# A change to a kernel

A Trainium2 kernel in Tile for eight cores. Each change is traced through the code before it is run; then its result is given, and at the end why.

## The inputs

From the reference program:

~~~python
D_MODEL = 2048
BATCH = 1
SEQ = 256
DEPTH = 1
MIX_WIDTH = D_MODEL
ATTN_WIDTH = MIX_WIDTH // 2
N_ATTN_HEADS = 8
HEAD_DIM = ATTN_WIDTH // N_ATTN_HEADS
ROT_DIM = HEAD_DIM // 4
ROPE_THETA = 500000.0
MOBA_BLOCK = 256
MOBA_TOPK = 3
Q_CHUNK = 32
REC_WIDTH = MIX_WIDTH - ATTN_WIDTH
N_REC_BLOCKS = 16
REC_BLOCK_DIM = REC_WIDTH // N_REC_BLOCKS
CONV_WIDTH = 4
RGLRU_C = 8.0
IN_COLS = 3 * ATTN_WIDTH + 2 * REC_WIDTH
D_FF = ((8 * D_MODEL // 3 + 127) // 128) * 128
FFN_HALF = 0.5
EPS = 1e-6
kernel_name = "macaron_moba_rglru_hybrid_layer"
_drawn_inputs = setup_float32
def setup_float32(seed: int = 0) -> dict:
    key = jax.random.key(0)
    ks = jax.random.split(key, 32)
    f32 = jnp.float32
    L = DEPTH
    def nrm(k, shape, scale):
        return jax.random.normal(k, shape, f32) * scale
    def gain(k, n):
        return 1.0 + 0.05 * jax.random.normal(k, (L, n), f32)
    a0 = jax.random.uniform(ks[13], (L, REC_WIDTH), f32, 0.9, 0.999)
    return {
        "x": nrm(ks[0], (BATCH, SEQ, D_MODEL), 1.0),
        "ffn1_pre_g": gain(ks[1], D_MODEL),
        "ffn1_w_gate_up": nrm(ks[2], (L, D_MODEL, 2 * D_FF), D_MODEL ** -0.5),
        "ffn1_w_down": nrm(ks[3], (L, D_FF, D_MODEL), D_FF ** -0.5),
        "ffn1_post_g": gain(ks[4], D_MODEL),
        "mix_pre_g": gain(ks[5], D_MODEL),
        "w_in": nrm(ks[6], (L, D_MODEL, IN_COLS), D_MODEL ** -0.5),
        "conv_w": nrm(ks[7], (L, CONV_WIDTH, REC_WIDTH), CONV_WIDTH ** -0.5),
        "conv_b": nrm(ks[8], (L, REC_WIDTH), 0.01),
        "rg_w_a": nrm(ks[9], (L, N_REC_BLOCKS, REC_BLOCK_DIM, REC_BLOCK_DIM), REC_BLOCK_DIM ** -0.5),
        "rg_b_a": nrm(ks[10], (L, REC_WIDTH), 0.01),
        "rg_w_x": nrm(ks[11], (L, N_REC_BLOCKS, REC_BLOCK_DIM, REC_BLOCK_DIM), REC_BLOCK_DIM ** -0.5),
        "rg_b_x": nrm(ks[12], (L, REC_WIDTH), 0.01),
        "rg_lambda": jnp.log(a0) - jnp.log1p(-a0),
        "attn_out_g": gain(ks[14], ATTN_WIDTH),
        "rec_out_g": gain(ks[15], REC_WIDTH),
        "w_out": nrm(ks[16], (L, MIX_WIDTH, D_MODEL), MIX_WIDTH ** -0.5),
        "mix_post_g": gain(ks[17], D_MODEL),
        "ffn2_pre_g": gain(ks[18], D_MODEL),
        "ffn2_w_gate_up": nrm(ks[19], (L, D_MODEL, 2 * D_FF), D_MODEL ** -0.5),
        "ffn2_w_down": nrm(ks[20], (L, D_FF, D_MODEL), D_FF ** -0.5),
        "ffn2_post_g": gain(ks[21], D_MODEL),
    }
def setup_float32(seed=0):
    import zlib
    import numpy as np
    out = dict(_drawn_inputs(seed))
    spreads = {}
    factors = {'conv_b': 3.109, 'rg_b_a': 42.243, 'rg_b_x': 26.089, 'ffn2_post_g': 3.493}
    for name, (base, spread) in spreads.items():
        noise = np.random.default_rng([zlib.crc32(name.encode()), seed]).standard_normal(out[name].shape)
        drawn = base * np.exp(spread * noise) if base else spread * noise
        out[name] = __import__('jax').numpy.asarray(drawn.astype(out[name].dtype))
    for name, factor in factors.items():
        out[name] = (out[name] * factor).astype(out[name].dtype)
    return out
def setup_inputs():
    return {k: jnp.asarray(v).astype(jnp.bfloat16) for k, v in setup_float32(0).items()}
~~~

## The kernel

This version passes the check below.

~~~python
import numpy as np
import ml_dtypes
from contextlib import ExitStack
import concourse.bass as bass
from concourse import mybir
C8 = ("core_a", "core_b", "hbm")
BF = mybir.dt.bfloat16
F32 = mybir.dt.float32
I32 = mybir.dt.int32
ACT = mybir.ActivationFunctionType
ALU = mybir.AluOpType
AX = mybir.AxisListType
ENG = mybir.EngineType
EPS = 1e-6
GROUPS = [list(range(8))]
def input_shard_spec():
    return {
        "ffn1_w_down": (None, C8, None),
        "ffn2_w_down": (None, C8, None),
        "w_out": (None, None, C8),
        "conv_w": (None, None, C8),
        "conv_b": (None, C8),
        "rg_w_a": (None, C8, None, None),
        "rg_b_a": (None, C8),
        "rg_w_x": (None, C8, None, None),
        "rg_b_x": (None, C8),
        "rg_lambda": (None, C8),
        "attn_out_g": (None, C8),
        "rec_out_g": (None, C8),
    }
def _consts():
    cb = np.zeros((128, 576), np.float32)
    cb[:, 0:128] = 1.0 / 2048
    q = np.arange(128)
    cb[:, 128:256] = np.where(q[None, :] > q[:, None], -1e30, 0.0)
    for m in range(16):
        cb[m + 16, 256 + m] = -1.0
        cb[m, 256 + 16 + m] = 1.0
    for p in range(128):
        cb[p, 288 + p % 16] = 1.0
        cb[p, 304 + 8 * (p % 16) + 7] = 1.0
    for c in range(8):
        cb[c, 440 + c:568:8] = 1.0
    cb[:, 570] = 1.0 / 1024
    cs = np.zeros((32, 512), np.float32)
    inv = 500000.0 ** (-np.arange(0, 32, 2, dtype=np.float32) / np.float32(32))
    ang = np.arange(256, dtype=np.float32)[None, :] * inv.astype(np.float32)[:, None]
    cs[:, 0:256] = np.concatenate([np.cos(ang), np.cos(ang)], 0)
    cs[:, 256:512] = np.concatenate([np.sin(ang), np.sin(ang)], 0)
    t = np.arange(128) // 8
    ct = ((t[:, None] == t[None, :]) / 2048.0).astype(np.float32)
    return cb.astype(ml_dtypes.bfloat16), cs, ct
def kernel(tc, ins, outs):
    nc = tc.nc
    V, S, T, G, Y = nc.vector, nc.scalar, nc.tensor, nc.gpsimd, nc.sync
    pid = nc.sync.partition_id()
    cb_np, cs_np, ct_np = _consts()
    cb_d = nc.inline_tensor(cb_np, name="cbf16")
    cs_d = nc.inline_tensor(cs_np, name="cossin")
    ct_d = nc.inline_tensor(ct_np, name="ctok")
    with ExitStack() as es:
        es.enter_context(tc.manual_schedule(engines={ENG.PE, ENG.Activation, ENG.DVE, ENG.Pool}))
        wp = es.enter_context(tc.sbuf_pool(name="wts", bufs=1))
        cp = es.enter_context(tc.sbuf_pool(name="cst", bufs=1))
        ap = es.enter_context(tc.sbuf_pool(name="act", bufs=1))
        sp = es.enter_context(tc.sbuf_pool(name="scr", bufs=2))
        pp = es.enter_context(tc.psum_pool(name="ps", bufs=1))
        ep = tc.alloc_tile_pool(name="early", bufs=1)
        def bank(tag, dt=F32):
            return pp.tile([128, 512 if dt == F32 else 1024], dt, tag=tag, bufs=3, name="bk" + tag)
        def sbank(dt=F32):
            return pp.tile([128, 512 if dt == F32 else 1024], dt, tag="s", bufs=2, name="sbk")
        dmas = []
        def wload(out, in_, depth=3):
            d = Y.dma_start(out, in_)
            if len(dmas) >= depth:
                tc.add_manual_dep(
                    d.ins, dmas[-depth].ins.name,
                    mybir.DependencyInfo(mybir.DependencyClass.Sync, mybir.DependencyReason.DATA),
                    reason="few loads in flight",
                )
            dmas.append(d)
            return d
        def lnexp_tables():
            S.add_instruction(mybir.InstLoadActFuncSet(name=nc.get_next_instruction_name(), ins=[], outs=[], act_func_set_id=6))
        vec = lambda n: ins[n].rearrange("o (k p) -> (o k) p", p=128)
        lnexp_tables()
        ident = cp.tile([128, 128], BF, name="ident")
        G.memset(ident[:], 0.0)
        G.affine_select(ident[:], ident[:], pattern=[[-1, 128]], compare_op=ALU.not_equal, fill=1.0, base=0, channel_multiplier=1)
        warm = ep.tile([128, 512], BF, name="warm")
        V.memset(warm[:], 0.0)
        epst = cp.tile([128, 1], F32, name="epst")
        V.memset(epst[:], EPS)
        dumt = cp.tile([128, 1], F32, name="dumt")
        onef = cp.tile([128, 128], F32, name="onef")
        V.memset(onef[:], 1.0)
        def touch(f):
            S.activation(dumt[:], epst[:], f)
        xt = [ep.tile([128, 2048], BF, tag="xt", bufs=2, name="xt") for h in range(2)]
        x0 = ins["x"][0]
        vg = cp.tile([16, 128], BF, name="vg1")
        Y.dma_start(xt[0][:, 0:1024], x0[0:128, 0:1024])
        Y.dma_start(vg[:], vec("ffn1_pre_g"))
        Y.dma_start(xt[0][:, 1024:2048], x0[0:128, 1024:2048])
        GU = {1: [], 2: []}
        def load_gu(n, k):
            W = ins[f"ffn{n}_w_gate_up"][0].rearrange("(k p) (t c) -> p k t c", p=128, t=2)
            w = wp.tile([128, 2, 688], BF, tag="wgu", bufs=16, name="wgu")
            wload(w[:], W[:, k, :, bass.ds(pid * 688, 688)])
            GU[n].append(w)
        wd = [wp.tile([128, 5, 512], BF, name=f"wd{c}") for c in range(4)]
        wdt = wp.tile([48, 2048], BF, name="wdt")
        def load_d(n):
            W = ins[f"ffn{n}_w_down"][0]
            wload(wdt[:], W[640:688, :])
            for c in range(4):
                for j0, j1 in ((0, 3), (3, 5)):
                    wload(wd[c][:, j0:j1], W[128 * j0:128 * j1, 512 * c:512 * c + 512].rearrange("(j p) f -> p j f", p=128))
        load_gu(1, 0)
        load_gu(1, 1)
        wload(xt[1][:], x0[128:256, :])
        for k in range(2, 16):
            load_gu(1, k)
        load_d(1)
        win = [wp.tile([128, 16, 128], BF, name=f"win{s}") for s in range(5)]
        WI = ins["w_in"][0].rearrange("(k p) (s c) -> p k s c", p=128, s=5)
        xo = cp.tile([32, 2048], BF, name="xo")
        for i, s in enumerate((3, 0, 1, 4, 2)):
            for b in range(4):
                wload(win[s][:, 4 * b:4 * b + 4], WI[:, 4 * b:4 * b + 4, s, bass.ds(pid * 128, 128)], 4)
            if i == 0:
                for h in range(2):
                    wload(xo[16 * h:16 * h + 16, :], x0[bass.ds(pid * 16 + 128 * h, 16), :], 4)
        wout = wp.tile([128, 16, 256], BF, name="wout")
        WO = ins["w_out"][0].rearrange("(k p) c -> p k c", p=128)
        for b in range(4):
            wload(wout[:, 4 * b:4 * b + 4], WO[:, 4 * b:4 * b + 4])
        cb = cp.tile([128, 576], BF, name="cb")
        cs = cp.tile([32, 512], F32, name="cs")
        ct = cp.tile([128, 128], F32, name="ct")
        par = cp.tile([128, 128], BF, name="par")
        G.memset(par[:], 0.0)
        wab = cp.tile([128, 2, 128], BF, name="wab")
        G.memset(wab[:], 0.0)
        for i, n in enumerate(["ffn1_post_g", "mix_pre_g", "mix_post_g", "ffn2_pre_g"]):
            G.dma_start(par[16 * i:16 * i + 16, :], vec(n))
        G.dma_start(par[80:84, :], ins["conv_w"][0])
        for i, n in enumerate(["conv_b", "rg_b_a", "rg_b_x", "rg_lambda", "attn_out_g", "rec_out_g"]):
            G.dma_start(par[84 + i:85 + i, :], ins[n][:, :])
        G.dma_start(cb[:], cb_d[:, :])
        for i, n in enumerate(["rg_w_a", "rg_w_x"]):
            for b in range(2):
                G.dma_start(wab[64 * b:64 * b + 64, i, 64 * b:64 * b + 64], ins[n][0, b])
        G.dma_start(cs[:], cs_d[:, :])
        G.dma_start(ct[:], ct_d[:, :])
        gf8 = cp.tile([8, 256], BF, name="gf8")
        G.dma_start(gf8[:], ins["ffn2_post_g"].rearrange("o (c f) -> (o c) f", c=8))
        ones = cb[:, 0:128]
        mask = cb[:, 128:256]
        rotm = cb[0:32, 256:288]
        sel = cb[:, 288:304]
        spread = lambda c: cb[:, 311 - c:439 - c]
        rep8 = cb[0:8, 440:568]
        onec = cb[:, 570:571]
        def two(shape, dt, name):
            return [ap.tile(shape, dt, name=f"{name}{h}") for h in range(2)]
        recv = [[ap.tile([128, 512], BF, name=f"rv{h}{c}") for c in range(4)] for h in range(2)]
        hAB = [ap.tile([128, 8, 16, 16], BF, name=f"hAB{h}") for h in range(2)]
        mg = two([128, 8, 258], BF, "mg")
        yr = two([128, 256], BF, "yr")
        fin = [hAB[h][:].rearrange("p r k a -> p r (k a)") for h in range(2)]
        shared = [t[:] for hh in recv for t in hh]
        shared += [t[:] for l in (mg, yr, hAB) for t in l]
        cc = es.enter_context(tc.collective(replica_groups=GROUPS, shared_outs=shared, sems=32))
        nsem = [0]
        def xfer(out, in_, **kw):
            s = cc.sems[nsem[0]]
            nsem[0] += 1
            inc = cc.remote_dma_broadcast_einops(out, in_, remote_sem=s, **kw)
            cc.wait_inc(s, inc, acquire=[out])
        A2A = "R (S a) f -> S (R a) f"
        def newton(v, shape, pool, tag, iters=2):
            y = pool.tile(shape, F32, tag=tag + "y", name="rsy")
            t = pool.tile(shape, F32, tag=tag + "t", name="rst")
            V.tensor_scalar(y.bitcast(I32)[:], v.bitcast(I32)[:], -0.5, 1597463007.0, ALU.mult, ALU.add)
            for _ in range(iters):
                V.tensor_tensor(t[:], y[:], y[:], ALU.mult)
                V.scalar_tensor_tensor(t[:], t[:], -0.5, v[:], ALU.mult, ALU.mult)
                V.scalar_tensor_tensor(y[:], t[:], 1.5, y[:], ALU.add, ALU.mult)
            return y
        def act_rsqrt(src, shape, tag, scale=1.0):
            l = sp.tile(shape, F32, tag=tag, name="lnt")
            S.activation(l[:], src, ACT.Ln, scale=scale, bias=epst[:])
            S.activation(l[:], l[:], ACT.Exp, scale=-0.5)
            return l
        wps = bank("g")
        for _ in range(7):
            T.matmul(wps[:], warm[:, 0:128], warm[:], start=True, stop=True)
        hT = [ep.tile([128, 16, 128], BF, name=f"hT1_{h}") for h in range(2)]
        g1 = cp.tile([128, 16], F32, name="g1")
        def x_in(h, q):
            tp = sbank(BF)
            for k in range(4):
                kk = 4 * q + k
                T.transpose(tp[:, 128 * k:128 * k + 128], xt[h][:, 128 * kk:128 * kk + 128], ident[:])
            V.tensor_tensor(
                hT[h][:, 4 * q:4 * q + 4, :], tp[:, 0:512].rearrange("p (k t) -> p k t", k=4),
                g1[:, 4 * q:4 * q + 4].unsqueeze(2).broadcast_to([128, 4, 128]), ALU.mult)
        vps = sbank(BF)
        T.transpose(vps[:, 0:16], vg[:], ident[0:16, 0:16])
        V.tensor_copy(g1[:], vps[:, 0:16])
        for q in range(4):
            x_in(0, q)
        def gu_mm(w, hsrc, k, banks):
            st, en = k == 0, k == 15
            b0, b1, b2 = banks
            plan = []
            for t in range(2):
                for j in range(4):
                    o = 256 * t + 128 * (j % 2)
                    plan.append(((b0, b1)[j // 2][:, o:o + 128], w[:, t, 128 * j:128 * j + 128], t == 0 and j % 2 == 0))
            plan.append((b2[:, 0:128], w[:, 0, 512:640], True))
            plan.append((b2[:, 128:256], w[:, 1, 512:640], False))
            return [(0.067, lambda o=o, lw=lw, f=f: T.matmul(o, lw, hsrc, start=st and f, stop=en, skip_group_check=True))
                    for o, lw, f in plan]
        def gu_tail(ws, hsrc, k0, k1, bk):
            return [(0.042, lambda k=k, t=t: T.matmul(bk[64 * t:64 * t + 48, 256:384], ws[k][:, t, 640:688], hsrc(k), start=False,
                                                      stop=k == 15, skip_group_check=True, tile_position=(0, 64 * t)))
                    for k in range(k0, k1) for t in range(2)]
        def ffn_evict(h, banks, rbc):
            b0, b1, b2 = banks
            hid = ap.tile([128, 6, 128], BF, tag=f"hid{h}", name="hid")
            def glu(g, u, out, parts, cols, mid=None):
                if rbc is not None:
                    gs = sp.tile([128, 256], F32, tag="gs", bufs=3, name="gs")
                    gs = gs[0:parts, 0:cols]
                    if cols == 256:
                        V.tensor_tensor(gs.rearrange("p (j t) -> p j t", j=2), g.rearrange("p (j t) -> p j t", j=2),
                                        rbc[0:parts].unsqueeze(1).broadcast_to([parts, 2, 128]), ALU.mult)
                    else:
                        V.tensor_tensor(gs, g, rbc[0:parts], ALU.mult)
                    g = gs
                if mid is None:
                    th = sp.tile([128, 256], F32, tag="th", bufs=3, name="th")
                    mid = th[0:parts, 0:cols]
                S.activation(mid, g, ACT.Silu)
                yield
                V.tensor_tensor(out, mid, u, ALU.mult)
                yield
            th2 = sp.tile([128, 128], F32, tag="th2", bufs=1, name="th2")
            gl = [glu(bk[:, 0:256], bk[:, 256:512], hid[:, 2 * bi:2 * bi + 2, :].rearrange("p j t -> p (j t)"), 128, 256)
                  for bi, bk in ((0, b0), (1, b1))]
            gl.append(glu(b2[:, 0:128], b2[:, 128:256], hid[:, 4, :], 128, 128))
            gl.append(glu(b2[0:48, 256:384], b2[64:112, 256:384], hid[0:48, 5, :], 48, 128, th2[64:112, :]))
            next(gl[0])
            for i in range(4):
                if i < 3:
                    next(gl[i + 1])
                next(gl[i])
            return hid
        def down_items(h, hid, c, scale):
            st = {}
            sc = scale if scale is not None else 1.0
            two = c == 3
            cuts = ((0, 256), (256, 512)) if two else ((0, 512),)
            def mm(j):
                if j == 0:
                    st["bk"] = [bank("g") for _ in cuts]
                for (c0, c1), bk in zip(cuts, st["bk"]):
                    w = wd[c][:, j, c0:c1] if j < 5 else wdt[:, 512 * c + c0:512 * c + c1]
                    hh = hid()[:, j, :] if j < 5 else hid()[0:48, 5, :]
                    T.matmul(bk[:, 0:c1 - c0], hh, w, start=j == 0, stop=j == 5)
            def evict():
                part = sp.tile([128, 512], BF, tag="part", bufs=4, name="part")
                bk = st["bk"]
                if c % 2 == 0 or two:
                    V.tensor_scalar(part[:, 0:cuts[0][1]], bk[0][:, 0:cuts[0][1]], sc, None, ALU.mult)
                if c % 2 == 1:
                    c0 = 256 if two else 0
                    S.activation(part[:, c0:512], bk[-1][:, 0:512 - c0], ACT.Copy, scale=sc)
                xfer(recv[h][c][:], part[:], rearrange=A2A)
            return [(0.28, lambda j=j: mm(j)) for j in range(6)] + [(0, evict)]
        def run(items):
            for _, f in items:
                f()
        queue = []
        def fill(us):
            while queue and us > 0:
                c, f = queue.pop(0)
                f()
                us -= c
        bck = lambda t: t[:].unsqueeze(1).broadcast_to([128, 16, 16])
        bca = lambda col: col.unsqueeze(2).broadcast_to([128, 16, 16])
        def stats(sq):
            ps = sbank()
            for k in range(16):
                T.matmul(ps[:, 0:16], ones, sq[:, 16 * k:16 * k + 16], start=k == 0, stop=k == 15)
            return act_rsqrt(ps[:, 0:16], [128, 16], "lnn")
        def norm_chain(fps, fview, gview, oview, gpre, xres, xnew, hout):
            sq = sp.tile([128, 256], BF, tag="sq", bufs=3, name="sq")
            S.activation(sq[:], fps, ACT.Square)
            fg = sp.tile([128, 16, 16], F32, tag="fg", name="fg")
            V.tensor_tensor(oview(fg), fview, gview, ALU.mult)
            yield
            r = stats(sq)
            V.tensor_tensor(fg[:], fg[:], bck(r), ALU.mult)
            V.tensor_tensor(xnew[:], fg[:], xres[:], ALU.add)
            sq2 = sp.tile([128, 256], BF, tag="sq", bufs=3, name="sq")
            S.activation(sq2[:], xnew[:].rearrange("p k a -> p (k a)"), ACT.Square)
            hg = sp.tile([128, 16, 16], F32, tag="hg", bufs=2, name="hg")
            V.tensor_tensor(hg[:], xnew[:], bca(gpre), ALU.mult)
            yield
            r2 = stats(sq2)
            hm = sp.tile([128, 16, 16], BF, tag="hm", name="hm")
            V.tensor_tensor(hm[:], hg[:], bck(r2), ALU.mult)
            xfer(hout[:], hm[:], repeat="R p k a -> S p R k a")
            yield
        def ffn1_norm(h):
            ps = sbank()
            for k in range(16):
                T.matmul(ps[:, 16 * k:16 * k + 16], recv[h][k // 4][:, 128 * (k % 4):128 * (k % 4) + 128], sel,
                         start=True, stop=True)
            yield from norm_chain(ps[:, 0:256], ps[:, 0:256].rearrange("p (k a) -> p k a", k=16), bca(gpost1[:]),
                                  lambda t: t[:], gmixpre, xres_[h], x1[h], hAB[h])
        def mix_norm(h):
            jr = lambda v: v.rearrange("p (r j) a -> p j r a", j=2)
            ps = sbank()
            for j in range(2):
                T.matmul(ps[:, 128 * j:128 * j + 128], yr[h][:, 128 * j:128 * j + 128], ident[:], start=True, stop=True)
            yield from norm_chain(ps[:, 0:256], ps[:, 0:256].rearrange("p (j r a) -> p j r a", j=2, r=8), jr(bca(gmixpost)),
                                  lambda t: jr(t[:]), g2pre, x1[h], x2[h], hAB[h])
        rtok, rbc = [], []
        def x_stats(h):
            ssq = sp.tile([128, 2], F32, tag="ssq", name="ssq")
            junk = sp.tile([128, 1024], BF, tag="junk", bufs=1, name="junk")
            for i in range(2):
                S.activation(junk[:], xt[h][:, 1024 * i:1024 * i + 1024], ACT.Square, accum_out=ssq[:, i:i + 1])
            l = sp.tile([128, 1], F32, tag="ssl", name="ssl")
            S.activation(l[:], ssq[:, 0:1], ACT.Identity, bias=ssq[:, 1:2])
            r = cp.tile([128, 1], F32, name=f"rtok{h}")
            S.activation(r[:], l[:], ACT.Ln, scale=1.0 / 2048, bias=epst[:])
            S.activation(r[:], r[:], ACT.Exp, scale=-0.5)
            if h == 1:
                for i in range(2):
                    S.activation(xt[1][:, 1024 * i:1024 * i + 1024], xt[1][:, 1024 * i:1024 * i + 1024], ACT.Copy, scale=r[:])
                return
            dg = sp.tile([128, 128], F32, tag="dg", bufs=1, name="dg")
            S.activation(dg[:], ident[:], ACT.Copy, scale=r[:])
            rtok.append(r)
            yield
            ps = sbank()
            T.matmul(ps[:, 0:128], onef[:], dg[:], start=True, stop=True)
            rb = cp.tile([128, 128], F32, name=f"rbc{h}")
            V.tensor_copy(rb[:], ps[:, 0:128])
            rbc.append(rb)
            yield
        prm = cp.tile([128, 128], F32, name="prm")
        gpost1 = cp.tile([128, 16], F32, name="gpost1")
        spm = cp.tile([128, 4], F32, name="spm")
        m4 = cp.tile([128, 1], F32, name="m4")
        bh = cp.tile([128, 2], F32, name="bh")
        cdg = cp.tile([128, 4, 128], BF, name="cdg")
        gfin = cp.tile([128, 256], F32, name="gfin")
        xres_ = [cp.tile([128, 16, 16], F32, name=f"xres{h}") for h in range(2)]
        gmixpre, gmixpost, g2pre = prm[:, 16:32], prm[:, 32:48], prm[:, 48:64]
        cbias, gat, grc = prm[:, 84:85], prm[:, 88:89], prm[:, 89:90]
        def params():
            pps = sbank(BF)
            T.transpose(pps[:, 0:128], par[:], ident[:])
            V.tensor_copy(prm[:], pps[:, 0:128])
            lam = prm[:, 87:88]
            V.tensor_scalar(spm[:, 0:1], lam, -1.0, None, ALU.mult)
            V.tensor_tensor(spm[:, 1:2], spm[:, 0:1], lam, ALU.min)
            S.activation(spm[:, 1:2], spm[:, 1:2], ACT.Exp)
            S.activation(spm[:, 2:3], spm[:, 1:2], ACT.Ln, bias=1.0)
            touch(ACT.Silu)
            V.tensor_scalar(spm[:, 0:1], spm[:, 0:1], 0.0, None, ALU.max)
            V.tensor_scalar(gpost1[:], prm[:, 0:16], 0.5, None, ALU.mult)
            V.tensor_scalar(bh[:], prm[:, 85:87], 0.5, None, ALU.mult)
            for j in range(4):
                V.tensor_scalar(cdg[:, j, :], ident[:], prm[:, 80 + j:81 + j], None, ALU.mult)
            V.tensor_tensor(spm[:, 0:1], spm[:, 0:1], spm[:, 2:3], ALU.add)
            V.tensor_scalar(m4[:], spm[:, 0:1], -4.0, None, ALU.mult)
        gub = [[bank(t) for _ in range(3)] for t in "gb"]
        hid = [None, None]
        xs0 = x_stats(0)
        next(xs0)
        for k in range(16):
            if k == 1:
                for _ in x_stats(1):
                    pass
            run(gu_mm(GU[1][k], hT[0][:, k, :], k, gub[0]))
            if k == 3:
                next(xs0)
            if 5 <= k < 9:
                x_in(1, k - 5)
            if k == 13:
                params()
            queue += gu_mm(GU[1][k], hT[1][:, k, :], k, gub[1])
            if k % 4 == 3:
                if k < 15:
                    run(gu_tail(GU[1], lambda k: hT[0][:, k, :], k - 3, k + 1, gub[0][2]))
                queue += gu_tail(GU[1], lambda k: hT[1][:, k, :], k - 3, k + 1, gub[1][2])
            if 9 <= k < 15:
                fill(0.25)
        run(gu_tail(GU[1], lambda k: hT[0][:, k, :], 12, 16, gub[0][2]))
        hid[0] = ffn_evict(0, gub[0], rbc[0][:])
        def glu1():
            hid[1] = ffn_evict(1, gub[1], None)
            touch(ACT.Exp)
        lnexp_tables()
        fill(1.3)
        for c in range(4):
            run(down_items(0, lambda: hid[0], c, rtok[0][:]))
            if c < 3:
                fill(0.3)
        queue.append((0, glu1))
        for c in range(4):
            queue += down_items(1, lambda: hid[1], c, None)
        x1 = [cp.tile([128, 16, 16], F32, name=f"x1_{h}") for h in range(2)]
        x2 = [cp.tile([128, 16, 16], F32, name=f"x2_{h}") for h in range(2)]
        def own_x():
            xps = sbank(BF)
            for k in range(16):
                T.transpose(xps[:, 32 * k:32 * k + 32], xo[:, 128 * k:128 * k + 128], ident[0:32, 0:32])
            for h in range(2):
                V.tensor_copy(xres_[h][:], xps[:, 0:512].rearrange("p (k a) -> p k a", k=16)[:, :, 16 * h:16 * h + 16])
        own_x()
        n0 = ffn1_norm(0)
        fill(2.2)
        next(n0)
        fill(0.45)
        next(n0)
        fill(1.3)
        next(n0)
        fill(2.5)
        while hid[1] is None:
            fill(0.01)
        for k in range(16):
            load_gu(2, k)
        n1 = ffn1_norm(1)
        xf = {}
        xz = ap.tile([128, 16, 136], BF, name="xz")
        def own_tok(h):
            if h == 0:
                G.memset(xz[:], 0.0)
                gps = sbank()
                T.matmul(gps[:, 0:256], rep8, gf8[:], start=True, stop=True)
                V.tensor_scalar(gfin[:], gps[:, 0:256], 0.5, None, ALU.mult)
            G.tensor_copy(xz[:].rearrange("p k (a c) -> p k a c", c=8)[:, :, 0:16, 7], x2[h][:])
            ps = sbank()
            for kk in range(2):
                for c in range(8):
                    T.matmul(ps[:, 128 * kk:128 * kk + 128], xz[:, 2 * c + kk, 7 - c:135 - c], ident[:],
                             start=c == 0, stop=c == 7)
            xf[h] = cp.tile([128, 256], F32, name=f"xf{h}")
            S.copy(xf[h][:], ps[:, 0:256])
        ep.release()
        mp = es.enter_context(tc.sbuf_pool(name="mix", bufs=2, reuse_waits="tile"))
        xrb = mp.tile([128, 260], BF, bufs=1, name="xrb")
        V.memset(xrb[:, 0:3], 0.0)
        hrec = mp.tile([128, 256], F32, bufs=1, name="hrec")
        qk, vt = [], []
        v3 = lambda o: o.rearrange("p (r a) -> p r a", r=8)
        def proj(h, s, out):
            for k in range(16):
                T.matmul(v3(out), win[s][:, k, :], hAB[h][:, :, k, :], start=k == 0, stop=k == 15)
        def mixer(h):
            t0 = 128 * h
            nk = 128 * (h + 1)
            sc = 128.0 ** -0.5
            msg = ap.tile([128, 258], BF, name=f"msg{h}")
            mt = lambda shape, dt, tag, bufs=2: mp.tile(shape, dt, tag=tag, bufs=bufs, name=tag)
            xcb, xc = mt([128, 128], BF, "xcb"), mt([128, 128], F32, "xc")
            qkb = mp.tile([128, 2, 128], BF, bufs=1, name=f"qk{h}")
            ro = mt([32, 2, 2, 128], F32, "ro")
            tr = mt([128, 2, 128], F32, "tr")
            tv, av = mt([128, 128], F32, "tv"), mt([128, 128], F32, "av")
            gr, gq = mt([128, 128], F32, "gr"), mt([128, 128], F32, "gq")
            w2, uv = mt([128, 128], F32, "w2"), mt([128, 128], F32, "uv")
            mx = mt([128, 4], F32, "mx")
            pf, pb, pT = mt([128, 256], F32, "pf"), mt([128, 256], BF, "pb"), mt([128, 256], BF, "pT")
            vT = mt([128, 128], BF, "vT")
            vb = mp.tile([128, 128], BF, bufs=1, name=f"v{h}")
            rc = mt([128, 128], F32, "rc")
            sqr, sqa = mt([128, 128], BF, "sqr"), mt([128, 128], BF, "sqa")
            qk.append(qkb)
            vt.append(vb)
            st = {}
            def p_xr():
                bx = bank("b")
                proj(h, 3, bx[:, 0:128])
                S.copy(xrb[:, 3 + t0:3 + t0 + 128], bx[:, 0:128])
            def p_q():
                st["qk"] = bank("b")
                proj(h, 0, st["qk"][:, 0:128])
                bc = bank("b")
                for j in range(4):
                    T.matmul(bc[:, 0:128], cdg[:, j, :], xrb[:, t0 + j:t0 + j + 128], start=j == 0, stop=j == 3)
                S.activation(xcb[:], bc[:, 0:128], ACT.Identity, bias=cbias)
                V.tensor_scalar(xc[:], bc[:, 0:128], cbias, None, ALU.add)
            def p_k():
                bqk = st["qk"]
                proj(h, 1, bqk[:, 128:256])
                S.copy(qkb[:].rearrange("p s t -> p (s t)"), bqk[:, 0:256])
                cos = cs[:, t0:t0 + 128].unsqueeze(1).broadcast_to([32, 2, 128])
                V.tensor_tensor(ro[:, 0], bqk[0:32, 0:256].rearrange("p (s t) -> p s t", s=2), cos, ALU.mult)
            def gates():
                bgt = bank("b")
                for i in range(2):
                    T.matmul(bgt[:, 128 * i:128 * i + 128], wab[:, i, :], xcb[:], start=True, stop=True)
                for i in range(2):
                    S.activation(tr[:, i, :], bgt[:, 128 * i:128 * i + 128], ACT.Tanh, scale=0.5, bias=bh[:, i:i + 1])
                S.activation(tv[:], tr[:, 0, :], ACT.Tanh, scale=m4[:], bias=m4[:])
                S.activation(av[:], tr[:, 0, :], ACT.Exp, scale=m4[:], bias=m4[:])
            def rope():
                brt = sbank()
                T.matmul(brt[0:32, 0:256], rotm, qkb[0:32].rearrange("p s t -> p (s t)"), start=True, stop=True)
                sin = cs[:, 256 + t0:256 + t0 + 128].unsqueeze(1).broadcast_to([32, 2, 128])
                V.tensor_tensor(ro[:, 1], brt[0:32, 0:256].rearrange("p (s t) -> p s t", s=2), sin, ALU.mult)
                V.tensor_tensor(qkb[0:32], ro[:, 0], ro[:, 1], ALU.add)
            def p_gr():
                bg = bank("b")
                proj(h, 4, bg[:, 0:128])
                S.copy(gr[:], bg[:, 0:128])
                G.tensor_tensor(gq[:], gr[:], gr[:], ALU.mult)
                G.tensor_scalar(gq[:], gq[:], 0.044715, 1.0, ALU.mult, ALU.add)
                G.tensor_tensor(gq[:], gq[:], gr[:], ALU.mult)
            def p_v():
                bv = bank("b")
                proj(h, 2, bv[:, 0:128])
                S.copy(vT[:], bv[:, 0:128])
            def v_tok():
                bvt = sbank(BF)
                T.transpose(bvt[:, 0:128], vT[:], ident[:])
                S.copy(vb[:], bvt[:, 0:128])
            def mult():
                V.scalar_tensor_tensor(w2[:], tv[:], -1.0, tv[:], ALU.add, ALU.mult)
                V.scalar_tensor_tensor(uv[:], tr[:, 1, :], 1.0, xc[:], ALU.add, ALU.mult)
                V.scalar_tensor_tensor(uv[:], tv[:], -0.5 * 2.0 ** 0.5, uv[:], ALU.mult, ALU.mult)
                st["rm"] = newton(w2, [128, 128], mp, "rm")
                V.tensor_tensor(uv[:], uv[:], st["rm"][:], ALU.mult)
            def scores():
                bs = bank("b")
                if h == 1:
                    T.matmul(bs[:, 0:128], qkb[:, 0, :], qk[0][:, 1, :], start=True, stop=True)
                T.matmul(bs[:, t0:t0 + 128], ident[:], mask, start=True, stop=False)
                T.matmul(bs[:, t0:t0 + 128], qkb[:, 0, :], qkb[:, 1, :], start=False, stop=True)
                V.tensor_reduce(mx[:, 0:1], bs[:, 0:nk], AX.X, ALU.max)
                V.tensor_scalar(mx[:, 1:2], mx[:, 0:1], -sc, None, ALU.mult)
                S.activation(pf[:, 0:nk], bs[:, 0:nk], ACT.Exp, scale=sc, bias=mx[:, 1:2], accum_out=mx[:, 2:3])
            def probs():
                V.reciprocal(mx[:, 3:4], mx[:, 2:3])
                V.tensor_scalar(pb[:, 0:nk], pf[:, 0:nk], mx[:, 3:4], None, ALU.mult)
            def probs_t():
                bt = bank("b", BF)
                for b in range(h + 1):
                    T.transpose(bt[:, 128 * b:128 * b + 128], pb[:, 128 * b:128 * b + 128], ident[:])
                S.copy(pT[:, 0:nk], bt[:, 0:nk])
            def gelu():
                S.activation(gq[:], gq[:], ACT.Tanh, scale=0.7978845608028654)
            def rec():
                V.tensor_tensor_scan(hrec[:, t0:t0 + 128], av[:], uv[:], 0.0 if h == 0 else hrec[:, t0 - 1:t0],
                                     ALU.mult, ALU.add)
                V.scalar_tensor_tensor(gq[:], gq[:], 1.0, gr[:], ALU.add, ALU.mult)
                V.scalar_tensor_tensor(rc[:], gq[:], 0.5, hrec[:, t0:t0 + 128], ALU.mult, ALU.mult)
                S.activation(sqr[:], rc[:], ACT.Square)
                V.tensor_scalar(msg[:, 128:256], rc[:], grc, None, ALU.mult)
            def attend():
                bo = bank("b")
                for b in range(h + 1):
                    T.matmul(bo[:, 0:128], vt[b][:], pT[:, 128 * b:128 * b + 128], start=b == 0, stop=b == h)
                S.activation(sqa[:], bo[:, 0:128], ACT.Square)
                V.tensor_scalar(msg[:, 0:128], bo[:, 0:128], gat, None, ALU.mult)
            def send():
                s2 = sbank()
                T.matmul(s2[:, 1:2], sqr[:], onec, start=True, stop=True)
                T.matmul(s2[:, 0:1], sqa[:], onec, start=True, stop=True)
                V.tensor_copy(msg[:, 256:258], s2[:, 0:2])
                xfer(mg[h][:], msg[:], repeat="R p f -> S p R f")
            return locals()
        def out_proj(h):
            bo = bank("gb"[h])
            for i in range(2):
                for r in range(8):
                    T.matmul(bo[:, 256 * i:256 * i + 256], mg[h][:, r, 128 * i:128 * i + 128], wout[:, 8 * i + r, :],
                             start=r == 0, stop=r == 7)
            tot = mp.tile([128, 2], F32, tag="tot", name="tot")
            V.tensor_reduce(tot[:], mg[h][:, :, 256:258].rearrange("p r s -> p s r"), AX.X, ALU.add)
            V.tensor_scalar(tot[:], tot[:], EPS, None, ALU.add)
            ry = newton(tot, [128, 2], mp, "ry")
            ya = mp.tile([128, 256], F32, tag="ya", bufs=1, name="ya")
            S.activation(ya[:], bo[:, 0:256], ACT.Copy, scale=ry[:, 0:1])
            yb = mp.tile([128, 256], BF, tag="yb", name="yb")
            V.scalar_tensor_tensor(yb[:], bo[:, 256:512], ry[:, 1:2], ya[:], ALU.mult, ALU.add)
            xfer(yr[h][:], yb[:], rearrange=A2A)
        m0, m1 = mixer(0), mixer(1)
        do = lambda m, names: [m[n]() for n in names.split()]
        do(m0, "p_xr")
        fill(0.8)
        do(m0, "p_q")
        fill(0.5)
        do(m0, "p_k gates")
        fill(0.5)
        do(m0, "rope p_gr mult scores")
        fill(1.0)
        do(m0, "p_v probs gelu")
        lnexp_tables()
        do(m0, "probs_t v_tok rec attend")
        fill(0.8)
        do(m0, "send")
        fill(100)
        load_d(2)
        out_proj(0)
        next(n1)
        n0 = mix_norm(0)
        next(n0)
        next(n1)
        next(n0)
        next(n1)
        next(n0)
        touch(ACT.Tanh)
        do(m1, "p_xr p_q p_k gates p_gr rope p_v scores mult")
        own_tok(0)
        hid2 = [None, None]
        after = {0: "probs gelu v_tok probs_t", 2: "rec attend", 3: "send"}
        for h in range(2):
            bks = [bank("gb"[h]) for _ in range(3)]
            for k in range(16):
                run(gu_mm(GU[2][k], hAB[h][:, :, k, :], k, bks))
                if h == 0:
                    do(m1, after.get(k, ""))
                    if k == 3:
                        lnexp_tables()
                    if k == 9:
                        out_proj(1)
                        n1 = mix_norm(1)
                    if k == 12:
                        next(n1)
                    if k == 13:
                        next(n1)
                    if k == 15:
                        next(n1)
                        touch(ACT.Silu)
            run(gu_tail(GU[2], lambda k: hAB[h][:, :, k, :], 0, 16, bks[2]))
            hid2[h] = ffn_evict(h, bks, None)
            if h == 0:
                for c in range(4):
                    queue += down_items(0, lambda: hid2[0], c, None)
                fill(3 * 1.68)
        lnexp_tables()
        fp = mp
        def finish(h):
            bf_ = bank("b")
            for c in range(8):
                T.matmul(bf_[:, 0:256], spread(c), recv[h][c // 2][:, 256 * (c % 2):256 * (c % 2) + 256],
                         start=c == 0, stop=c == 7)
            jk = fp.tile([128, 256], BF, tag="jk", name="jk")
            fs = fp.tile([128, 1], F32, tag="fs", name="fs")
            S.activation(jk[:], bf_[:, 0:256], ACT.Square, accum_out=fs[:])
            fg = fp.tile([128, 256], F32, tag="fgf", name="fgf")
            V.tensor_tensor(fg[:], bf_[:, 0:256], gfin[:], ALU.mult)
            yield
            bst = sbank()
            T.matmul(bst[:, 0:1], ct[:], fs[:], start=True, stop=True)
            rf = act_rsqrt(bst[:, 0:1], [128, 1], "lnf")
            ob = fp.tile([128, 256], BF, tag="ob", name="ob")
            V.scalar_tensor_tensor(ob[:], fg[:], rf[:], xf[h][:], ALU.mult, ALU.add)
            xfer(fin[h], ob[:], repeat="R p f -> S p R f")
            od = outs[0][0][128 * h:128 * h + 128].rearrange("(r a) (c f) -> (a c) r f", r=8, c=8)
            for i in range(2):
                (nc.sync, nc.scalar)[i if h else 0].dma_start(od[:, 4 * i:4 * i + 4], fin[h][:, 4 * i:4 * i + 4, :])
            yield
        fill(100)
        for c in range(4):
            queue += down_items(1, lambda: hid2[1], c, None)
        fill(2.0)
        f0 = finish(0)
        next(f0)
        fill(0.7)
        next(f0)
        fill(100)
        own_tok(1)
        for _ in finish(1):
            pass
~~~

## The check

Each version is built for the chip and then run in the instruction-level simulator with its race detector on. The run must end, and the outputs must be finite and agree with the reference within bounds. A version can fail by a data race, a semaphore race, a deadlock, NaN or inf, wrong values, a read of memory that it has not written, or a refusal by the build. The simulator fills memory that was never written with NaN and refuses most reads of bytes that still belong to an earlier tile. Tile gives a tile its slot at its first write; tiles of one tag take their slots in the order in which the code first writes them, while other ready work may be reordered; a deadlock over slots is found when the kernel is built. The race detector takes semaphore waits and drains, with what follows from them, as order. Queue order serves between TensorE's matmuls and transposes, except in the row-tile case below; on another engine it does not order a compute instruction's write after an earlier compute instruction's read, whatever the distance. It also counts as data races, when nothing orders them, two engines on one PSUM bank and 32-partition quadrant, reads included; two matmuls from different row tiles of one tiling mode into one bank and quadrant; and two Pool instructions in which different Q7 cores both read or both write the same 16 partitions, the cores being counted from each operand's start partition. A wait on an engine's compute instruction covers its earlier compute instructions. Most reads of SBUF or PSUM bytes last written under another tensor's name are refused, padding included.

## Change 1, to the kernel above

~~~diff
--- before.py
+++ after.py
@@ -117,21 +117,21 @@
             for c in range(4):
                 for j0, j1 in ((0, 3), (3, 5)):
                     wload(wd[c][:, j0:j1], W[128 * j0:128 * j1, 512 * c:512 * c + 512].rearrange("(j p) f -> p j f", p=128))
+        xo = cp.tile([32, 2048], BF, name="xo")
         load_gu(1, 0)
         load_gu(1, 1)
         wload(xt[1][:], x0[128:256, :])
         for k in range(2, 16):
             load_gu(1, k)
+            if k == 12:
+                for h in range(2):
+                    wload(xo[16 * h:16 * h + 16, :], x0[bass.ds(pid * 16 + 128 * h, 16), :], 4)
         load_d(1)
         win = [wp.tile([128, 16, 128], BF, name=f"win{s}") for s in range(5)]
         WI = ins["w_in"][0].rearrange("(k p) (s c) -> p k s c", p=128, s=5)
-        xo = cp.tile([32, 2048], BF, name="xo")
-        for i, s in enumerate((3, 0, 1, 4, 2)):
+        for s in (3, 0, 1, 4, 2):
             for b in range(4):
                 wload(win[s][:, 4 * b:4 * b + 4], WI[:, 4 * b:4 * b + 4, s, bass.ds(pid * 128, 128)], 4)
-            if i == 0:
-                for h in range(2):
-                    wload(xo[16 * h:16 * h + 16, :], x0[bass.ds(pid * 16 + 128 * h, 16), :], 4)
         wout = wp.tile([128, 16, 256], BF, name="wout")
         WO = ins["w_out"][0].rearrange("(k p) c -> p k c", p=128)
         for b in range(4):
@@ -197,7 +197,7 @@
         wps = bank("g")
         for _ in range(7):
             T.matmul(wps[:], warm[:, 0:128], warm[:], start=True, stop=True)
-        hT = [ep.tile([128, 16, 128], BF, name=f"hT1_{h}") for h in range(2)]
+        hT = [(ep, cp)[h].tile([128, 16, 128], BF, name=f"hT1_{h}") for h in range(2)]
         g1 = cp.tile([128, 16], F32, name="g1")
         def x_in(h, q):
             tp = sbank(BF)
@@ -228,7 +228,7 @@
             return [(0.042, lambda k=k, t=t: T.matmul(bk[64 * t:64 * t + 48, 256:384], ws[k][:, t, 640:688], hsrc(k), start=False,
                                                       stop=k == 15, skip_group_check=True, tile_position=(0, 64 * t)))
                     for k in range(k0, k1) for t in range(2)]
-        def ffn_evict(h, banks, rbc):
+        def ffn_evict(h, banks, rbc, tanh=False):
             b0, b1, b2 = banks
             hid = ap.tile([128, 6, 128], BF, tag=f"hid{h}", name="hid")
             def glu(g, u, out, parts, cols, mid=None):
@@ -244,8 +244,13 @@
                 if mid is None:
                     th = sp.tile([128, 256], F32, tag="th", bufs=3, name="th")
                     mid = th[0:parts, 0:cols]
-                S.activation(mid, g, ACT.Silu)
-                yield
+                if tanh:
+                    S.activation(mid, g, ACT.Tanh, scale=0.5)
+                    yield
+                    V.scalar_tensor_tensor(mid, mid, 1.0, g, ALU.add, ALU.mult)
+                else:
+                    S.activation(mid, g, ACT.Silu)
+                    yield
                 V.tensor_tensor(out, mid, u, ALU.mult)
                 yield
             th2 = sp.tile([128, 128], F32, tag="th2", bufs=1, name="th2")
@@ -259,7 +264,7 @@
                     next(gl[i + 1])
                 next(gl[i])
             return hid
-        def down_items(h, hid, c, scale):
+        def down_items(h, hid, c, scale, only=None):
             st = {}
             sc = scale if scale is not None else 1.0
             two = c == 3
@@ -274,9 +279,10 @@
             def evict():
                 part = sp.tile([128, 512], BF, tag="part", bufs=4, name="part")
                 bk = st["bk"]
-                if c % 2 == 0 or two:
+                act = c % 2 == 1 if only is None else only
+                if not act or two:
                     V.tensor_scalar(part[:, 0:cuts[0][1]], bk[0][:, 0:cuts[0][1]], sc, None, ALU.mult)
-                if c % 2 == 1:
+                if act or two:
                     c0 = 256 if two else 0
                     S.activation(part[:, c0:512], bk[-1][:, 0:512 - c0], ACT.Copy, scale=sc)
                 xfer(recv[h][c][:], part[:], rearrange=A2A)
@@ -384,6 +390,14 @@
             V.tensor_scalar(m4[:], spm[:, 0:1], -4.0, None, ALU.mult)
         gub = [[bank(t) for _ in range(3)] for t in "gb"]
         hid = [None, None]
+        x1 = [cp.tile([128, 16, 16], F32, name=f"x1_{h}") for h in range(2)]
+        x2 = [cp.tile([128, 16, 16], F32, name=f"x2_{h}") for h in range(2)]
+        def own_x():
+            xps = sbank(BF)
+            for k in range(16):
+                T.transpose(xps[:, 32 * k:32 * k + 32], xo[:, 128 * k:128 * k + 128], ident[0:32, 0:32])
+            for h in range(2):
+                V.tensor_copy(xres_[h][:], xps[:, 0:512].rearrange("p (k a) -> p k a", k=16)[:, :, 16 * h:16 * h + 16])
         xs0 = x_stats(0)
         next(xs0)
         for k in range(16):
@@ -397,6 +411,11 @@
                 x_in(1, k - 5)
             if k == 13:
                 params()
+            if k == 15:
+                own_x()
+                gps = sbank()
+                T.matmul(gps[:, 0:256], rep8, gf8[:], start=True, stop=True)
+                V.tensor_scalar(gfin[:], gps[:, 0:256], 0.5, None, ALU.mult)
             queue += gu_mm(GU[1][k], hT[1][:, k, :], k, gub[1])
             if k % 4 == 3:
                 if k < 15:
@@ -407,8 +426,7 @@
         run(gu_tail(GU[1], lambda k: hT[0][:, k, :], 12, 16, gub[0][2]))
         hid[0] = ffn_evict(0, gub[0], rbc[0][:])
         def glu1():
-            hid[1] = ffn_evict(1, gub[1], None)
-            touch(ACT.Exp)
+            hid[1] = ffn_evict(1, gub[1], None, True)
         lnexp_tables()
         fill(1.3)
         for c in range(4):
@@ -417,37 +435,21 @@
                 fill(0.3)
         queue.append((0, glu1))
         for c in range(4):
-            queue += down_items(1, lambda: hid[1], c, None)
-        x1 = [cp.tile([128, 16, 16], F32, name=f"x1_{h}") for h in range(2)]
-        x2 = [cp.tile([128, 16, 16], F32, name=f"x2_{h}") for h in range(2)]
-        def own_x():
-            xps = sbank(BF)
-            for k in range(16):
-                T.transpose(xps[:, 32 * k:32 * k + 32], xo[:, 128 * k:128 * k + 128], ident[0:32, 0:32])
-            for h in range(2):
-                V.tensor_copy(xres_[h][:], xps[:, 0:512].rearrange("p (k a) -> p k a", k=16)[:, :, 16 * h:16 * h + 16])
-        own_x()
+            queue += down_items(1, lambda: hid[1], c, 0.5, True)
         n0 = ffn1_norm(0)
-        fill(2.2)
+        fill(1.9)
         next(n0)
         fill(0.45)
         next(n0)
         fill(1.3)
         next(n0)
-        fill(2.5)
-        while hid[1] is None:
-            fill(0.01)
-        for k in range(16):
-            load_gu(2, k)
+        touch(ACT.Tanh)
+        fill(2.6)
         n1 = ffn1_norm(1)
         xf = {}
         xz = ap.tile([128, 16, 136], BF, name="xz")
+        G.memset(xz[:], 0.0)
         def own_tok(h):
-            if h == 0:
-                G.memset(xz[:], 0.0)
-                gps = sbank()
-                T.matmul(gps[:, 0:256], rep8, gf8[:], start=True, stop=True)
-                V.tensor_scalar(gfin[:], gps[:, 0:256], 0.5, None, ALU.mult)
             G.tensor_copy(xz[:].rearrange("p k (a c) -> p k a c", c=8)[:, :, 0:16, 7], x2[h][:])
             ps = sbank()
             for kk in range(2):
@@ -489,13 +491,13 @@
             vt.append(vb)
             st = {}
             def p_xr():
-                bx = bank("b")
+                bx = bank("gb"[h])
                 proj(h, 3, bx[:, 0:128])
                 S.copy(xrb[:, 3 + t0:3 + t0 + 128], bx[:, 0:128])
             def p_q():
-                st["qk"] = bank("b")
+                st["qk"] = bank("gb"[h])
                 proj(h, 0, st["qk"][:, 0:128])
-                bc = bank("b")
+                bc = bank("gb"[h])
                 for j in range(4):
                     T.matmul(bc[:, 0:128], cdg[:, j, :], xrb[:, t0 + j:t0 + j + 128], start=j == 0, stop=j == 3)
                 S.activation(xcb[:], bc[:, 0:128], ACT.Identity, bias=cbias)
@@ -538,9 +540,15 @@
             def mult():
                 V.scalar_tensor_tensor(w2[:], tv[:], -1.0, tv[:], ALU.add, ALU.mult)
                 V.scalar_tensor_tensor(uv[:], tr[:, 1, :], 1.0, xc[:], ALU.add, ALU.mult)
-                V.scalar_tensor_tensor(uv[:], tv[:], -0.5 * 2.0 ** 0.5, uv[:], ALU.mult, ALU.mult)
-                st["rm"] = newton(w2, [128, 128], mp, "rm")
-                V.tensor_tensor(uv[:], uv[:], st["rm"][:], ALU.mult)
+                V.scalar_tensor_tensor(uv[:], tv[:], -0.5 * 0.375 * 2.0 ** 0.5, uv[:], ALU.mult, ALU.mult)
+            def root():
+                y, p = mt([128, 128], F32, "ry3"), mt([128, 128], F32, "rp3")
+                V.tensor_scalar(y.bitcast(I32)[:], w2.bitcast(I32)[:], -0.5, 1597463007.0, ALU.mult, ALU.add)
+                V.tensor_tensor(p[:], y[:], y[:], ALU.mult)
+                V.tensor_tensor(uv[:], uv[:], y[:], ALU.mult)
+                V.tensor_tensor(p[:], p[:], w2[:], ALU.mult)
+                V.scalar_tensor_tensor(p[:], p[:], -10.0 / 3.0, p[:], ALU.add, ALU.mult)
+                V.scalar_tensor_tensor(uv[:], p[:], 5.0, uv[:], ALU.add, ALU.mult)
             def scores():
                 bs = bank("b")
                 if h == 1:
@@ -598,57 +606,64 @@
         m0, m1 = mixer(0), mixer(1)
         do = lambda m, names: [m[n]() for n in names.split()]
         do(m0, "p_xr")
-        fill(0.8)
+        fill(0.3)
         do(m0, "p_q")
-        fill(0.5)
-        do(m0, "p_k gates")
-        fill(0.5)
-        do(m0, "rope p_gr mult scores")
-        fill(1.0)
-        do(m0, "p_v probs gelu")
+        while hid[1] is None:
+            fill(0.01)
+        for k in range(16):
+            load_gu(2, k)
+        do(m0, "p_k gates rope")
+        fill(0.6)
+        do(m0, "p_gr scores mult probs root")
+        fill(0.6)
+        do(m0, "p_v gelu")
         lnexp_tables()
-        do(m0, "probs_t v_tok rec attend")
-        fill(0.8)
+        do(m0, "probs_t v_tok rec")
+        fill(0.6)
+        do(m0, "attend")
+        fill(0.6)
         do(m0, "send")
         fill(100)
         load_d(2)
+        next(n1)
         out_proj(0)
         next(n1)
         n0 = mix_norm(0)
-        next(n0)
         next(n1)
         next(n0)
-        next(n1)
+        next(n0)
+        do(m1, "p_xr")
         next(n0)
         touch(ACT.Tanh)
-        do(m1, "p_xr p_q p_k gates p_gr rope p_v scores mult")
-        own_tok(0)
+        do(m1, "p_q p_k gates")
         hid2 = [None, None]
-        after = {0: "probs gelu v_tok probs_t", 2: "rec attend", 3: "send"}
+        after = {0: "p_gr rope", 1: "p_v", 2: "scores mult probs root gelu v_tok", 4: "probs_t rec", 5: "attend", 6: "send"}
         for h in range(2):
             bks = [bank("gb"[h]) for _ in range(3)]
             for k in range(16):
                 run(gu_mm(GU[2][k], hAB[h][:, :, k, :], k, bks))
                 if h == 0:
                     do(m1, after.get(k, ""))
-                    if k == 3:
+                    if k == 6:
                         lnexp_tables()
-                    if k == 9:
+                    if k == 10:
+                        own_tok(0)
+                    if k == 11:
                         out_proj(1)
                         n1 = mix_norm(1)
-                    if k == 12:
-                        next(n1)
-                    if k == 13:
-                        next(n1)
-                    if k == 15:
-                        next(n1)
-                        touch(ACT.Silu)
             run(gu_tail(GU[2], lambda k: hAB[h][:, :, k, :], 0, 16, bks[2]))
             hid2[h] = ffn_evict(h, bks, None)
             if h == 0:
                 for c in range(4):
                     queue += down_items(0, lambda: hid2[0], c, None)
-                fill(3 * 1.68)
+                fill(1.0)
+                next(n1)
+                fill(0.6)
+                next(n1)
+                fill(1.5)
+                next(n1)
+                touch(ACT.Silu)
+                fill(2.0)
         lnexp_tables()
         fp = mp
         def finish(h):
~~~

### Trace

1. Hunks in order.
 - `xo` tile and its two loads move from the `win` loop to `k == 12` of the first `load_gu` loop (pool `cst`, sync queue).
 - `hT1_1` moves from pool `early` to `cst` (4096 B per partition).
 - `ffn_evict` gains `tanh`: Tanh, then a `scalar_tensor_tensor` on `mid` and PSUM `g`.
 - `down_items` gains `only` (choice of evicting engine).
 - `x1`, `x2`, `own_x` and the `gfin` matmul move to `k == 15` of the first gate/up loop (tag "s").
 - `glu1` uses tanh; its down scale becomes 0.5.
 - The wait for `hid[1]` and `load_gu(2, k)` move behind `p_q` of m0; the `xz` memset moves up.
 - `p_xr` and `p_q` take `bank("gb"[h])`.
 - `root` replaces `newton` for "rm" (new tags "ry3", "rp3").
 - Mixer calls, `n0`/`n1` steps, `own_tok(0)` and `out_proj(1)` are reordered.

2. `xo`. The tile is created before `load_gu(1, 0)`; each load writes 16 rows, so rows 0..31 are written. The manual dependency names `dmas[-4]`, a weight load 4 back that waits on no compute. The first reader is `own_x` at `k == 15`, and Tile adds the wait. No cycle.

3. Is an `early` tile read after `ep.release()`? At that line the queue may still hold `gu_mm(GU[1][k], hT[1][:, k, :], ...)`. Those items read `hT[1]`, now in `cst`. `hT[0]` is read only by direct `run` calls; `warm`, `xt[0]` and `xt[1]` have their last reads by `x_in(1, 3)` at k = 8. None is left.

4. Space, bytes per partition, rounded to 32.
 - `wts`: 16·2752 + 4·5120 + 4096 + 5·4096 + 8192 = 97280.
 - `cst`: the old tiles total 21728, largest `xo` 4096, `cs` 2048, and 2048 for each pair `xres`, `x1`, `x2`, `xf`; with `hT1_1`, 25824.
 - `act`: recv 8192, hAB 8192, mg 8256, yr 1024, hid 3072, xz 4352, msg 1088: 34176.
 - `scr`: part 4096, gs 3072, th 3072, junk 2048, fg 2048, hg 2048, sq 1536, hm 1024, th2 512, dg 512, small 320: 20288.
 - `mix`: xrb 544, hrec 1024, ro 4096, tr 2048, six fp32 pairs 6144, xc 1024, xcb 512, qk 1024, pf 2048, pb and pT 2048, vT and v 1024, rc 1024, sqr and sqa 1024, ry3 and rp3 2048, ya and yb 2048, fgf 2048, jk and ob 2048, small 320: 32096.
 - `mix` lies over the released `early` (1024 + 8192 + 4096 = 13312), so it counts instead of it.
 
 The total is 209664. The Trainium skill (SBUF) gives about 208 KiB usable, so about 3,200 B remain. The old "rmy" and "rmtt" type tiles are no longer created, which pays for the two new tags. It fits, narrowly.

5. tanh arithmetic. silu(g) = 0.5·g·(1 + tanh(g/2)). The code forms `(mid + 1.0) * g`, twice silu, then multiplies by `u`; `down_items(1, ..., 0.5, True)` restores the half at eviction. `rbc` is None and `xt[1]` was prescaled by `r`, so `g` is already normalised. Values agree.

6. Are the operands of that instruction legal? `mid` is fp32 in SBUF and `g` is in PSUM: one PSUM input. In the tail, `mid = th2[64:112]` starts in quadrant 2 and `g = b2[0:48, ...]` in quadrant 0. The Trainium skill (VectorE) puts the different-quadrant refusal and the hang on two SBUF inputs; here only one is in SBUF. The multiply by `u` that follows has SBUF `mid` at 64 and PSUM `u` at 64. No fault.

7. Eviction engine. With `only=True`, c = 0..2 use ScalarE over all 512 columns (`c0 = 0`, `bk[-1]` the only bank). c = 3 has `two`: VectorE writes 0:256 from `bk[0]`, ScalarE 256:512 from `bk[-1]`. With `only=None` the choices equal the old ones. All of `part` is written before `xfer`.

8. Do PSUM slots deadlock while `gub[1]` keeps all three "b" banks? `p_xr` and `p_q` of m0 now use "g": bx, qk, bc, in slots left by `down_items(0, ...)`, whose evictions come earlier. The loop `fill(0.01)` drains the remaining gate/up items, runs `glu1` (cost 0), then pops one more item, `mm(0)` of c = 0, a fourth "g" tile. That one can take bx's slot, released by the `S.copy` to `xrb`. The qk bank is released in `p_k`, before `fill(0.6)` pops three more items; c = 1 starts later still. `gates` takes "b" only after `glu1`, whose reads release those banks. Every wait points backwards in code order.

9. Two writers in the qk bank: `p_q` fills columns 0:128, then `p_k` starts a group in 128:256. The start clears bits, not data, and the first group is finished; no later accumulate touches 0:128. Closed.

10. Could `load_gu(2, k)` overwrite weights still wanted? The tag "wgu" has 16 buffers. The while loop ends only when `hid[1]` is set, and `glu1` stands behind every `GU[1]` matmul in the queue. So every reader is recorded before the new tiles are written.

11. `own_x` and `gps` at k = 15 use tag "s" with 2 buffers. Each is evicted by the VectorE lines right after it, and queue items use no "s" bank. `gfin`, `xres_`, `rep8` and `gf8` all exist by then. `finish` still finds `gfin` written.

12. `root`. Let e = y²·w2. The code forms p = e(e − 10/3), then (p + 5)·uv·y, with 0.375 folded into `mult`. That is y(15 − 10e + 3e²)/8, the third-order step for 1/√w2. A start error of 3.4 % becomes about 2.5·0.034³, or 1e-4, below bf16 rounding. w2 = (tv − 1)·tv is positive as tv is negative. For w2 = 0, y² is about 1.7e38, still finite. `root` is in `locals()`, so `do` finds it.

13. Mixer order. m0: p_xr, p_q, p_k, gates, rope, p_gr, scores, mult, probs, root, p_v, gelu, probs_t, v_tok, rec, attend, send. m1: p_q p_k gates; k=0 p_gr rope; k=1 p_v; k=2 scores mult probs root gelu v_tok; k=4 probs_t rec; k=5 attend; k=6 send. Each producer precedes its consumer. `mg[1]` is sent at k=6 and read by `out_proj(1)` at k=11.

14. Can a peer overwrite `hAB[1]` early? The second write comes from `mix_norm(1)`, which needs `yr[1]` from every core. A core sends that after `out_proj(1)` on TensorE, behind its m1 projections (the last at k = 1). The h = 1 gate/up loop starts after the third `next(n1)`. For `hAB[0]`, `yr[0]` follows all m0 projections likewise. Xfers number 8+2+2+2+2+8+2 = 26 of 32 semaphores, one each.

15. Interleaved norms: n1 completes its third step before n0's first. "sq" 3, "fg" 2 and "lnn" 2 rotate in code order. `x1[1]` precedes `mix_norm(1)`. `own_tok(0)` at k = 10 reads `x2[0]`, set in n0's second step; the `xz` memset is earlier, and Tile orders the copy after it.

16. Activation tables: after `ffn_evict` of h = 0 with Silu, `n1` uses Ln and Exp with no `lnexp_tables()` between. The Trainium skill (ScalarE) says a back-end pass puts a load before every activation that needs one, so this costs time only.

17. Weighing. No step leaves a fault. The riskiest access is the reuse of `early` space with gate/up work still queued; it closes with `(ep, cp)[h].tile`. What remains is the space margin of about 3,200 B. The forecast is a pass.

Verdict before the run: it passes the check (chance of passing: 83 in 100).

### Result

The version passed the check.

## Why change 1 passed

A near version deadlocked:

~~~text
concourse.bass_interp.DeadlockException: Deadlock detected!
Tile wgu_1071 (needed by I-1072, InstDMACopy from kernel.py::75) is waiting for a slot of tag 'wgu' (without tag= or offset=, a tile's tag is its name) of pool 'wts' (bufs=16); all of that tag's slots are held by wgu_1047, wgu_1049, wgu_1051, wgu_1053, wgu_1055, wgu_1057, wgu_1059, wgu_1061, wgu_1063, wgu_1065, wgu_1067, wgu_1069, wgu_166, wgu_170, wgu_172, wgu_174.
Tile bkb_957 (needed by I-958, InstMatmult from kernel.py::470) is waiting for a slot of tag 'b' of pool 'ps' (bufs=3); all of that tag's slots are held by bkb_309, bkb_310, bkb_311.
[cut]
~~~

From that version to this one:

~~~diff
--- before.py
+++ after.py
@@ -492,11 +492,11 @@
             st = {}
             def p_xr():
-                bx = bank("b")
+                bx = bank("gb"[h])
                 proj(h, 3, bx[:, 0:128])
                 S.copy(xrb[:, 3 + t0:3 + t0 + 128], bx[:, 0:128])
             def p_q():
-                st["qk"] = bank("b")
+                st["qk"] = bank("gb"[h])
                 proj(h, 0, st["qk"][:, 0:128])
-                bc = bank("b")
+                bc = bank("gb"[h])
                 for j in range(4):
                     T.matmul(bc[:, 0:128], cdg[:, j, :], xrb[:, t0 + j:t0 + j + 128], start=j == 0, stop=j == 3)
~~~

The easiest place to break is the "b" tag. `gub` opens all three "b" banks for the second half's gate/up sums. They are freed only when `glu1` reads them, and `glu1` waits in `queue` behind the gate/up matmuls. Before `p_xr` of m0 the fills amount to about 10 µs of roughly 12 µs of such work, so part of it is still queued. PE is under `manual_schedule`, so code order stands.

`bx = bank("gb"[h])`, and the same in `p_q` for qk and bc, takes "g" for m0. Those slots come from `down_items(0, ...)`, whose evictions stand earlier. `while hid[1] is None` then runs the queue through `glu1` before `gates` asks for "b"; the down items after the first, `mm(0)` of c = 0, stay queued.

The near version asks for "b" in `p_xr`. Its message shows `bkb_957`, needed by an `InstMatmult`, waiting while `bkb_309`, `bkb_310` and `bkb_311` hold all three slots. Before `p_xr` of m0 only `gub` opens "b" banks, so the three are `gub[1]`, and the next "b" tile in code order is `bx`. The matmuls that would let `glu1` free them stand behind that matmul on PE. The wgu wait likely follows: twelve new tiles and four old ones (`wgu_166`, `wgu_170`, `wgu_172`, `wgu_174`) fill 16 slots, and the old ones' readers are stuck too. The rule comes from the message and the code: a tile waits for a slot whose holder can be released only after later work on the same queue.

The trace in hindsight. The forecast was right. Step 8 decided it: it follows the "g" and "b" slots through `p_xr`, `p_q` and `glu1`.

Step 1 is false in two places: the `xo` tile moves before `load_gu(1, 0)`, with only its loads at `k == 12`, and `x1`, `x2` and the definition of `own_x` move before the gate/up loop, with only the call and the `gfin` lines at `k == 15`. Neither changes the forecast.

Step 4 is false in a name: "the old "rmy" and "rmtt" type tiles"; `tag + "y"` and `tag + "t"` with "rm" give "rmy" and "rmt". Its sums recount to 209664 B and about 3,200 B left.

Step 13 is false in its list: "m1: p_q p_k gates" leaves out `do(m1, "p_xr")`, which runs before the last `next(n0)`.

Step 17 ranks the `early` reuse as riskiest; the near run shows the "b" slots were the tight place. The result settles the space margin, and the reordering for the simulator only; the chip is not run.

To carry over. When work is pulled ahead of queued matmuls on a manually scheduled engine, list which PSUM tag's slots the queued work still holds, and check that the earlier code takes its banks from a tag whose readers stand before it.
